# A change to a kernel

A Trainium2 kernel in raw Bass. Each change is traced through the code before it is run; then its result is given, and at the end why.

## The inputs

From the reference program:

~~~python
D_MODEL = 1024
BATCH = 1
SEQ = 512
DEPTH = 1
CHUNK = 64
D_RNN = 1024
RNN_BLOCKS = 16
RNN_BLOCK_DIM = D_RNN // RNN_BLOCKS
CONV_WIDTH = 4
LRU_C = 8.0
N_HEADS = 16
N_KV_HEADS = 4
HEAD_DIM = 64
D_ATTN = N_HEADS * HEAD_DIM
D_KV = N_KV_HEADS * HEAD_DIM
IDX_HEADS = 8
IDX_DIM = 64
TOPK_MAX = 256
D_FF = 4 * D_MODEL
N_BRANCHES = 2
EPS = 1e-6
SPLITS = (D_RNN, D_RNN, D_ATTN, D_KV, D_KV, IDX_HEADS * IDX_DIM, IDX_DIM, IDX_HEADS, N_BRANCHES * D_MODEL)
D_IN = D_RNN + D_RNN + D_ATTN + D_KV + D_KV + IDX_HEADS * IDX_DIM + IDX_DIM + IDX_HEADS + N_BRANCHES * D_MODEL
MEM_LEN = 256
GLA_HEADS = 4
GLA_DK = 64
GLA_DV = 128
GLA_RANK = 16
GLA_TAU = 16.0
GLA_CHUNK = 64
SWA_HEADS = 8
SWA_KV_HEADS = 2
SWA_DH = 64
WINDOW = 128
REL_BUCKETS = 32
REL_MAX_DIST = 128
CROSS_HEADS = 4
CROSS_DH = D_MODEL // CROSS_HEADS
D_FF_2 = 2816
CONV_WIDTH_2 = 3
GLA_KW = GLA_HEADS * GLA_DK
GLA_VW = GLA_HEADS * GLA_DV
SWA_QW = SWA_HEADS * SWA_DH
SWA_KVW = SWA_KV_HEADS * SWA_DH
def setup_inputs(seed=0):
    out = dict(first_inputs(seed))
    for name, value in second_inputs(seed + 1).items():
        if name != "x":
            out[name + "_2"] = value
    return out
def setup_inputs(seed=0):
    import zlib
    import numpy as np
    out = dict(_drawn_inputs(seed))
    spreads = {}
    factors = {'norm1_w': 3.591,
     'rg_ba': 8.0,
     'rg_bx': 8.0,
     'q_norm_w': 8.0,
     'k_norm_w': 8.0,
     'idx_k_norm_w': 6.307,
     'gate_b': 8.0,
     'norm2_w': 2.814,
     'norm_mix_2': 4.761,
     'b_alpha_2': 3.636,
     'gla_gain_2': 8.0,
     'sinks_2': 45.048,
     'norm_cross_2': 8.0,
     'norm_mem_2': 8.0,
     'norm_ffn_2': 15.76,
     'conv_b_2': 32.405,
     'norm_final_2': 8.076}
    for name, (base, spread) in spreads.items():
        noise = np.random.default_rng([zlib.crc32(name.encode()), seed]).standard_normal(out[name].shape)
        drawn = base * np.exp(spread * noise) if base else spread * noise
        out[name] = __import__('jax').numpy.asarray(drawn.astype(out[name].dtype))
    for name, factor in factors.items():
        out[name] = (out[name] * factor).astype(out[name].dtype)
    return out
~~~

## The kernel

This version passes the check below. Parts that the changes do not touch are left out, as marked.

~~~python
from contextlib import ExitStack
import numpy as np
import concourse.bass as bass
from concourse import mybir
F32 = mybir.dt.float32
F32R = mybir.dt.float32r
BF16 = mybir.dt.bfloat16
I32 = mybir.dt.int32
ALU = mybir.AluOpType
ACT = mybir.ActivationFunctionType
AX = mybir.AxisListType.X
ds = bass.ds
P = 128
T = 512
D = 1024
KT = D // P
QT = T // P
MEM = 256
EPS = 1e-6
SLOTS = 4
J_IK = 0
J_IQ = 1
J_K = 5
J_V = 7
J_Q = 9
J_RNN = 17
J_MIX = 33
J_G1 = 49
J_OA = 57
J_OUT = 65
J_FF = 73
J_IN2 = 137
J_OUT2 = 156
J_QC = 164
J_MEM = 172
J_OC = 188
J_FF2 = 196
FF2_GROUPS = (8, 8, 6)
J_END = J_FF2 + 2 * sum(FF2_GROUPS) + 8 * len(FF2_GROUPS)
assert J_END % SLOTS == 0
VEC = {}
NVEC = 0
# ... lines 43 to 48 left out
UNSEEN = -2.0e38
TAKEN = -3.0e38
TOP_K = 128
SEL_ROWS = 32
Y_ATT = 9
MASKED = -1.0e30
GELU_A = 0.7978845608028654
GELU_B = 0.044715
class Steps:
    def __init__(self, eng, sem):
        self.eng, self.sem, self.n, self.more = eng, sem, 0, 0
    def did(self, ins):
        ins.then_inc(self.sem, 1)
        self.n += 1
    def wait(self):
        self.eng.wait_ge(self.sem, self.more + self.n)
    def enter(self, i, per):
        self.more = self.more + i * per
        return self.n
    def leave(self, began, count, per, more):
        assert self.n - began == per, (self.n - began, per)
        self.n, self.more = began + per * count, more
def heads_of_tile(t):
    return (t, 4 + t) if t < 4 else (4 + t, 8 + t)
def build(nc, w_all, x_t, mem_t, vecs, consts, sel_c, rg_w, consts2, row_table, out):
    with ExitStack() as ctx:
        def sb(name, shape, dt=F32):
            return ctx.enter_context(nc.sbuf_tensor(name, shape, dt))
        def sem(name):
            return ctx.enter_context(nc.semaphore(name))
# ... lines 79 to 98 left out
        sq = sb("sq", [P, 2, T])
        acc = sb("acc", [P, T])
        row = acc
        rstd = sb("rstd", [P, T])
        arena = sb("arena", [P, 38, T])
        x = arena[:, 30:38, :]
        def tiles(i, n=1):
            return arena[:, i:i + n, :]
        def flat(ap):
            return ap.rearrange("p a b -> p (a b)")
        p1 = tiles(0, 17)
        score = tiles(17, 3)
        kz = tiles(20, 4)
        vz = tiles(24, 4).rearrange("p g (t c) -> p g t c", c=P)
        keep = flat(tiles(28, 2)).bitcast(BF16).rearrange("p (t c) -> p t c", c=T)
        ikz = tiles(30, 2)
        rel = tiles(32, 2)
        q_raw = tiles(9, 8)
        y_att = tiles(Y_ATT, 8)
        prob = tiles(30, 4)
        prob_t = tiles(34, 4)
        q_now = tiles(17, 2)
        mix = tiles(0, 8)
        gate = arena[:, 19, :]
        sg1 = tiles(20, 8)
        act_t = tiles(0, 2)
        act_s = tiles(2, 2)
        PAD = 8
        rx = [flat(tiles(32, 2))[:, 0:PAD + T], flat(tiles(34, 2))[:, 0:PAD + T]]
        rg = [arena[:, 0, :], arena[:, 1, :]]
        rc = [arena[:, 2, :], arena[:, 3, :]]
# ... lines 130 to 134 left out
        in2 = tiles(0, 19)
        in2_tile = [12] + list(range(12)) + list(range(13, 19))
        c2 = flat(tiles(27, 2))
        w_alpha = c2[:, 0:256]
        rel_rows = c2[:, 256:384]
        bucket = c2[:, 384:768]
        g_qd = tiles(19, 4)
        g_ki = tiles(23, 2)
        g_ke = tiles(25, 2).rearrange("p a b -> p (a b)").rearrange("p (t c) -> p t c", c=256)
        g_bc = tiles(27, 2)
        g_e = arena[:, 29, :]
        g_vt = [arena[:, i, :].rearrange("p (t c) -> p t c", c=P) for i in (27, 28, 29, 0)]
        g_st = flat(tiles(4, 4)).rearrange("p (a n c) -> p a n c", a=2, c=P)
        g_at = [arena[:, i, :] for i in (1, 2, 3, 12)]
        g_o = tiles(23, 4)
        s_kz = tiles(2, 2)
        s_vz = tiles(17, 2).rearrange("p g (t c) -> p g t c", c=P)
        s_bias = flat(tiles(4, 4)).rearrange("p (h c) -> p h c", c=256)
        s_toep = flat(tiles(19, 4)).rearrange("p (h c) -> p h c", c=256)
        s_p = [flat(tiles(i, 2)).rearrange("p (n c) -> p n c", c=256) for i in (19, 21)]
        s_pt = [flat(tiles(i, 2)).rearrange("p (n c) -> p n c", c=P) for i in (27, 0)]
        s_y = tiles(13, 4)
        row_sb = arena[:, 29, :]
        c_q = tiles(0, 8)
        c_k = flat(tiles(8, 4)).rearrange("p (k c) -> p k c", c=MEM)
        c_v = flat(tiles(12, 4)).rearrange("p (e c) -> p e c", c=D)
        c_p = [flat(tiles(i, 2)).rearrange("p (n c) -> p n c", c=MEM) for i in (22, 24)]
        c_pt = [tiles(20, 2), tiles(26, 2)]
        c_vt = flat(tiles(16, 4)).rearrange("p (k c) -> p k c", c=MEM)
        memx = flat(tiles(20, 4)).rearrange("p (k c) -> p k c", c=MEM)
        rstd_m = arena[:, 28, 0:MEM]
# ... lines 166 to 170 left out
        job_ps = [ctx.enter_context(nc.psum_tensor(f"job{i}", [P, T], F32)) for i in range(2)]
        s_ps = [ctx.enter_context(nc.psum_tensor(f"score{i}", [P, T], F32)) for i in range(3)]
        t_ps = [ctx.enter_context(nc.psum_tensor(f"turn{i}", [P, T], F32)) for i in range(2)]
        o_ps = ctx.enter_context(nc.psum_tensor("o", [P, T], F32))
# ... lines 175 to 178 left out
        SEMS = {}
        def s(name):
            if name not in SEMS:
                SEMS[name] = sem(name)
            return SEMS[name]
        def vcol(name, i=0, n=1):
            if isinstance(i, int):
                return vec[:, VEC[name] + i:VEC[name] + i + n]
            return vec[:, ds(i + VEC[name], n)]
        def at(t, i):
            return t[:, i, :] if isinstance(i, int) else flat(t[:, ds(i, 1), :])
        block = ctx.enter_context(nc.Block())
        @block.sync
        def _(sp):
            for sl in range(SLOTS):
                if sl >= 1:
                    sp.wait_ge(x_landed[sl], 16)
                sp.dma_start(raw[:, sl], w_all[sl]).then_inc(raw_landed[sl], 16)
            with sp.Fori(1, J_END // SLOTS) as i:
                for sl in range(SLOTS):
                    sp.wait_ge(s("lo_ready"), i * SLOTS + (sl + 1 - SLOTS))
                    sp.dma_start(raw[:, sl], w_all[ds(i * SLOTS + sl, 1)].rearrange("a p c -> p (a c)")).then_inc(
                        raw_landed[sl], 16)
        @block.gpsimd
        def _(pool):
            nc.gpsimd.memset(rbuf[:], 0.0).then_inc(s("zeroed"), 1)
            with pool.Fori(0, J_END // SLOTS) as i:
                for sl in range(SLOTS):
                    pool.wait_ge(s("hi_ready"), i * SLOTS + (sl + 1))
                    nc.gpsimd.tensor_tensor(w_lo[:, sl], raw[:, sl], w_hi[:, sl].bitcast(F32),
                                            ALU.subtract).then_inc(s("lo_ready"), 1)
# ... lines 210 to 220 left out
        def stat_cols(c):
            return {2: rbuf[:, :, 0:20], 5: rbuf[:, :, 0:8], 7: rbuf[:, 0:2, 0:2]}.get(c, rbuf[:, :, 0:2])
        @block.tensor
        def _(pe):
            mm, tp = nc.tensor.matmul, nc.tensor.transpose
            def block_of(k, kts, hi, lo, n=T, last=7):
                sl, ps = k % SLOTS, job_ps[k % 2]
                for kt in kts:
                    c = slice(kt * P, kt * P + P)
                    mm(ps[:, 0:n], w_hi[:, sl, c], hi[:, kt, 0:n], start=kt == 0, stop=False)
                    mm(ps[:, 0:n], w_hi[:, sl, c], lo[:, kt, 0:n], start=False, stop=False)
                    ins = mm(ps[:, 0:n], w_lo[:, sl, c], hi[:, kt, 0:n], start=False, stop=kt == last)
                return ins
            def open_job(k, m=0):
                pe.wait_ge(s("lo_ready"), 4 * m + (k + 1))
                if not (isinstance(m, int) and k + 4 * m < 2):
                    pe.wait_ge(s("job_taken"), 4 * m + (k - 1))
            def job(k, hi, lo, m=0, n=T, last=7, tiles_ready=None):
                open_job(k, m)
                if tiles_ready is None:
                    block_of(k, range(last + 1), hi, lo, n, last).then_inc(s("job_done"), 1)
                    return
                counts, base = tiles_ready
                for kt in range(last + 1):
                    pe.wait_ge(counts, base + kt + 1)
                    ins = block_of(k, [kt], hi, lo, n, last)
                ins.then_inc(s("job_done"), 1)
            def sum_stat(src, col, rhs):
                for t in range(QT):
                    ins = mm(sums[:, t, col:col + 2], src[:, t * P:t * P + P], rhs, start=True, stop=True)
                return ins
            def turn_stat(c):
                pe.wait_ge(s("st_inv"), c + 1)
                for t in range(QT):
                    ins = tp(s_ps[2][:, t * P:t * P + P], rbuf[:, t, :], ident)
                ins.then_inc(s("st_turn"), 1)
            def spread(t, ps):
                return mm(ps, sel[:, t, :], row[0:SEL_ROWS, :], start=True, stop=True)
            def norm_stat(c, n):
                pe.wait_ge(s("acc_done"), 8 * n + 8)
                sum_stat(acc, 0, ones2).then_inc(s("st_sum"), 1)
            def norm_spread(c, k=None, hi=None, lo=None, n=T):
                if k is not None:
                    open_job(k)
                    block_of(k, range(0, 4), hi, lo, n)
                turn_stat(c)
                if k is not None:
                    block_of(k, range(4, 6), hi, lo, n)
                pe.wait_ge(s("st_row"), c + 1)
                spread(0, t_ps[0][:]).then_inc(s("norm_spread"), 1)
                if k is not None:
                    block_of(k, range(6, 8), hi, lo, n).then_inc(s("job_done"), 1)
# ... lines 273 to 281 left out
            for t in range(QT):
                ins = tp(t_ps[1][:, t * P:t * P + P], p1[:, 0, t * P:t * P + P], ident)
            ins.then_inc(s("iw_turned"), 1)
            pe.wait_ge(s("st_row"), 2)
            pe.wait_ge(s("rstd_ready"), 1)
            spread(0, t_ps[0][:]).then_inc(s("qk_spread"), 1)
            job(J_IQ + 3, a_hi, a_lo)
            job(J_K, a_hi, a_lo)
            job(J_K + 1, a_hi, a_lo)
            pe.wait_ge(s("ik_landed"), 16)
            pe.wait_ge(s("job_taken"), 5)
            for n in range(24):
                t, h = 1 + n // 8, n % 8
                if n >= 3:
                    pe.wait_ge(s("idx_relu"), n - 2)
                mm(s_ps[n % 3][:, 0:P * (t + 1)], p1[:, J_IQ + h // 2, t * P:t * P + P],
                   ikz[:, h % 2, 0:P * (t + 1)], start=True, stop=True).then_inc(s("idx_mm"), 1)
            job(J_V, a_hi, a_lo)
            job(J_V + 1, a_hi, a_lo)
            pe.wait_ge(s("qk_sq"), 2)
            sum_stat(sq[:, 1], 0, halves).then_inc(s("qk_sum"), 1)
            with pe.Fori(0, 2) as i:
                for k in range(4):
                    job(J_Q + k, a_hi, a_lo, m=i)
                    pe.wait_ge(s("qk_sq"), 4 * i + (k + 3))
                    for t in range(QT):
                        ins = mm(o_ps[:, ds(i * 8 + (t * 32 + 2 * k + 2), 2)], sq[:, k % 2, t * P:t * P + P],
                                 halves, start=True, stop=True)
                    ins.then_inc(s("qk_sum"), 1)
            turn_v = [t_ps[0], t_ps[1]]
            pe.wait_ge(s("iw_ready"), 1)
            for c in range(2):
# ... lines 314 to 323 left out
            for n in range(10):
                if n >= 4:
                    pe.wait_ge(s("qk_normed"), n - 3)
                spread(n, (t_ps + s_ps)[n % 4][:]).then_inc(s("qk_spread"), 1)
            def rnn_gates(u, i):
                pe.wait_ge(s("conv_done"), i * 2 + (u + 1))
                pe.wait_ge(s("rgw_landed"), (i + 1) * 16)
                for c in range(2):
                    ins = mm(rnn_ps[u][c][:], rgw[:, u, c * P:c * P + P], rc[u], start=True, stop=True)
                ins.then_inc(s("rnn_mm"), 1)
            def rnn_body(i, ahead):
                job(J_RNN + 2, a_hi, a_lo, m=i)
                job(J_RNN + 3, a_hi, a_lo, m=i)
                rnn_gates(0, i)
                if ahead:
                    job(J_RNN + 4, a_hi, a_lo, m=i)
                    rnn_gates(1, i)
                    job(J_RNN + 5, a_hi, a_lo, m=i)
# ... lines 342 to 345 left out
            def head(kvt, i, hh):
# ... lines 347 to 350 left out
                def scores(qt, ps):
                    w = P * (qt + 1)
                    mm(ps[:, 0:w], identb[:], keep[:, qt, 0:w], start=True, stop=False)
                    mm(ps[:, 0:w], q_now[:, u, qt * P:qt * P + P], kz[:, 2 * kvt + half, 0:w],
                       start=False, stop=True).then_inc(s("att_mm"), 1)
                if half == 0:
                    pe.wait_ge(s("q_copied"), i * 2 + (kvt * 4 + u + 1))
# ... lines 358 to 399 left out
            def jobs8(k, hi, lo, m=0, tiles_ready=None, n=T, last=7):
                with pe.Fori(0, 2) as i:
                    for c in range(4):
                        job(k + c, hi, lo, m=i + m, n=n, last=last, tiles_ready=tiles_ready if c == 0 else None)
# ... lines 404 to 420 left out
            def in2_jobs(first, n):
                for k in range(J_IN2 + first, J_IN2 + first + n):
                    job(k, b_hi, b_lo)
# ... lines 424 to 427 left out
            pe.wait_ge(s("c2_landed"), 16)
            pe.wait_ge(s("job_taken"), J_IN2 + 1)
            mm(s_ps[2][:, 0:384], rel_rows, bucket, start=True, stop=True).then_inc(s("rel_mm"), 1)
            for c in range(2):
                ins = mm(s_ps[c][:], w_alpha[:, c * P:c * P + P], in2[:, 12, :], start=True, stop=True)
            ins.then_inc(s("gla_z"), 1)
            in2_jobs(3, 7)
            pe.wait_ge(s("job_taken"), J_IN2 + 9)
            for h in range(4):
                if h == 2:
# ... lines 438 to 450 left out
            def gla_products(h):
                for t in range(QT):
                    c = slice(t * P, t * P + P)
                    ins = mm((s_ps + s_ps)[h][:, c], g_ki[:, h // 2, c], g_qd[:, h, c], start=True, stop=True)
                ins.then_inc(s("gla_att"), 1)
# ... lines 456 to 489 left out
            for h in range(4):
# ... lines 491 to 493 left out
                ins = sum_stat(sq[:, h % 2], 2 * h, ones2)
                ins.then_inc(s("st_sum") if h == 3 else s("go_sum"), 1)
            pe.wait_ge(s("job_taken"), J_OUT2)
            for t in range(QT):
                ins = tp(t_ps[0][:, t * P:t * P + P], in2[:, 18, t * P:t * P + P], ident)
            ins.then_inc(s("sv_turned"), 1)
            def bias_band(c):
                mm(t_ps[(c + 1) % 2][:], flip, s_toep[:, 2 * c:2 * c + 2, :], start=True, stop=True).then_inc(
                    s("bias_mm"), 1)
            def go_spread(h):
                spread(h, job_ps[h % 2][:]).then_inc(s("go_spread"), 1)
            pe.wait_ge(s("toep_landed"), 16)
            bias_band(0)
            turn_stat(5)
            pe.wait_ge(s("swa_values"), 1)
            bias_band(1)
            for c in (2, 3):
                pe.wait_ge(s("bias_ready"), c - 1)
                bias_band(c)
            banks = ((s_ps[0], s_ps[1]), (s_ps[2], o_ps))
            def swa_scores(n):
                t, half = n // 2, n % 2
                if n >= 2:
                    pe.wait_ge(s("swa_s"), n - 1)
                for b in range(QT):
                    k0 = max(b - 1, 0) * P
                    c0 = b % 2 * 256 + (P if b == 0 else 0)
                    ins = mm(banks[n % 2][b // 2][:, c0:b % 2 * 256 + 256], in2[:, 13 + t, b * P:b * P + P],
                             s_kz[:, half, k0:(b + 1) * P], start=True, stop=True)
                ins.then_inc(s("swa_mm"), 1)
            pe.wait_ge(s("swa_keys"), 1)
            swa_scores(0)
            pe.wait_ge(s("st_row"), 6)
            go_spread(0)
            go_spread(1)
            swa_scores(1)
            for h in (2, 3):
                pe.wait_ge(s("go_normed"), h - 1)
                go_spread(h)
            for n in range(8):
                t, half = n // 2, n % 2
                pe.wait_ge(s("swa_prob"), n + 1)
                if n >= 1:
                    pe.wait_ge(s("swa_pt"), 2 * n)
                for c in range(2):
                    for b in (2 * c, 2 * c + 1):
                        for e in range(2):
                            if b == 0 and e == 0:
                                continue
                            ins = tp(t_ps[c][:, (b % 2 * 2 + e) * P:(b % 2 * 2 + e + 1) * P],
                                     s_p[n % 2][:, b, e * P:e * P + P], ident)
                    ins.then_inc(s("swa_turn"), 1)
                if n < 6:
                    swa_scores(n + 2)
                pe.wait_ge(s("swa_pt"), 2 * n + 2)
                if n == 0:
                    pe.wait_ge(s("go_normed"), 4)
                if half == 0 and t >= 2:
                    pe.wait_ge(s("swa_out"), t - 1)
                for b in range(QT):
                    for e in range(2):
                        if b == 0 and e == 0:
                            continue
                        ins = mm(job_ps[t % 2][:, b * P:b * P + P], s_vz[:, half, b - 1 + e, :],
                                 s_pt[n % 2][:, 2 * b + e, :], start=half == 0 and b == 0,
                                 stop=half == 1 and b == 3 and e == 1, skip_group_check=True)
                ins.then_inc(s("swa_pv"), 1)
            pe.wait_ge(s("swa_out"), 4)
            jobs8(J_OUT2, a_hi, a_lo, tiles_ready=(s("y2lo_ready"), 0))
# ... lines 563 to 579 left out
            def cross_scores(c):
                if c >= 2:
                    pe.wait_ge(s("cr_exp"), 4 * (c - 1))
                for q in range(QT):
                    for e in range(2):
                        ins = mm(banks[c % 2][q // 2][:, q % 2 * 256:q % 2 * 256 + 256],
                                 c_q[:, 2 * c + e, q * P:q * P + P], c_k[:, 2 * c + e, :],
                                 start=e == 0, stop=e == 1)
                ins.then_inc(s("cr_mm"), 1)
# ... lines 589 to 648 left out
        def _(act):
            fn = nc.scalar.activation
            def split(k, m=0):
                sl = k % SLOTS
                act.wait_ge(raw_landed[sl], 16 * m + 16 * (k // SLOTS + 1))
                if not (isinstance(m, int) and k + 4 * m < SLOTS):
                    act.wait_ge(s("job_done"), 4 * m + (k - 3))
                fn(w_hi[:, sl], raw[:, sl], ACT.Copy).then_inc(s("hi_ready"), 1)
            def root(c):
                act.wait_ge(s("st_ms"), c + 1)
                fn(stat_cols(c), stat_cols(c), ACT.Sqrt).then_inc(s("st_root"), 1)
            def rows(c):
                act.wait_ge(s("st_turn"), c + 1)
                fn(row[:], s_ps[2][:], ACT.Copy).then_inc(s("st_row"), 1)
            def take_rstd(n, dst=None, w=T):
                act.wait_ge(s("norm_spread"), n)
                fn(rstd[:] if dst is None else dst, t_ps[0][:, 0:w], ACT.Copy).then_inc(s("rstd_ready"), 1)
            def square_tile(n, f, src):
                if 8 * n + f >= 2:
                    act.wait_ge(s("acc_done"), max(8 * n + f - 1, 1))
                fn(sq[:, f % 2, :], src, ACT.Square).then_inc(s("sq_ready"), 1)
            def prep(n, f, name, hi):
                square_tile(n, f, x[:, f, :])
                fn(hi[:, f, :], x[:, f, :], ACT.Copy, scale=vcol(name, f)).then_inc(s("xhi_ready"), 1)
            def load_x():
                for c in range(4):
                    act.dma_start(x[:, 2 * c:2 * c + 2, :],
                                  x_t[2 * c:2 * c + 2].rearrange("k p t -> p k t")).then_inc(x_landed[c], 16)
# ... lines 677 to 680 left out
            act.wait_ge(s("vec_landed"), 16)
            fn(small[:, 0:8], vcol("lam", 0, 8), ACT.Abs).then_inc(s("lam_step"), 1)
            act.wait_ge(s("lam_step"), 1)
            fn(small[:, 0:8], small[:, 0:8], ACT.Exp, scale=-1.0).then_inc(s("lam_step"), 1)
            act.wait_ge(s("lam_step"), 2)
            fn(small[:, 0:8], small[:, 0:8], ACT.Ln, bias=1.0).then_inc(s("lam_step"), 1)
            for f in range(8):
                act.wait_ge(x_landed[f // 2], 16)
                fn(a_hi[:, f, :], x[:, f, :], ACT.Copy, scale=vcol("norm1", f)).then_inc(s("xhi_ready"), 1)
                if f == 0:
                    split(0)
# ... lines 692 to 696 left out
            split(4)
            rows(0)
            take_rstd(1)
            split(5)
            act.wait_ge(s("job_taken"), 1)
            act.wait_ge(s("acc_done"), 8)
            fn(sq[:, 0, :], p1[:, 0, :], ACT.Square).then_inc(s("qk_sq"), 1)
            split(6)
            root(1)
            rows(1)
            act.wait_ge(s("iw_turned"), 1)
            fn(iw, t_ps[1][:].rearrange("p (t c) -> p t c", c=P)[:, :, 64:72], ACT.Copy,
               scale=float((64 ** -0.5) * (8 ** -0.5))).then_inc(s("iw_ready"), 1)
            split(7)
            act.wait_ge(s("ik_normed"), 1)
            act.dma_start(ikz[64:128, 1, :], ikz[0:64, 0, :]).then_inc(s("ik_landed"), 16)
            split(8)
            split(9)
            for n in range(24):
                t = 1 + n // 8
                act.wait_ge(s("idx_mm"), n + 1)
                if n >= 2:
                    act.wait_ge(s("idx_acc"), n - 1)
                fn(rel[:, n % 2, 0:P * (t + 1)], s_ps[n % 3][:, 0:P * (t + 1)], ACT.Relu).then_inc(s("idx_relu"), 1)
                if n == 12:
                    act.wait_ge(s("job_taken"), J_K + 1)
                    fn(sq[:, 1, :], p1[:, J_K, :], ACT.Square).then_inc(s("qk_sq"), 1)
            split(10)
            act.wait_ge(s("job_taken"), J_K + 2)
            fn(sq[:, 0, :], p1[:, J_K + 1, :], ACT.Square).then_inc(s("qk_sq"), 1)
            split(11)
            with act.Fori(0, 2) as i:
                for c in range(4):
                    split(J_Q + 3 + c, i)
                    act.wait_ge(s("job_taken"), i * 4 + (J_Q + c + 1))
                    act.wait_ge(s("qk_sum"), i * 4 + (c + 1))
                    fn(sq[:, (c + 1) % 2, :], at(p1, i * 4 + (J_Q + c)), ACT.Square).then_inc(s("qk_sq"), 1)
            act.wait_ge(s("kv_zeroed"), 2)
            for c in range(2):
# ... lines 736 to 743 left out
            def conv_head(u, i):
                act.wait_ge(s("job_taken"), i * 4 + (J_RNN + 2 * u + 1))
                f = i * 2 + u
                fn(rc[u], rx[u][:, PAD:PAD + T], ACT.Identity, scale=vcol("conv_w", f + 24),
                   bias=vcol("conv_b", f)).then_inc(s("conv_head"), 1)
            def gelu_square(u, i):
                act.wait_ge(s("job_taken"), i * 4 + (J_RNN + 2 * u + 2))
                fn(sq[:, u, :], rg[u], ACT.Square).then_inc(s("gelu_sq"), 1)
            def rnn_decay(u, i):
                f, n = i * 2 + u, i * 2 + (u + 1)
                act.wait_ge(s("rnn_mm"), n)
                fn(rr[u], rnn_ps[u][0][:], ACT.Tanh, scale=0.5, bias=half_ba_at(f)).then_inc(s("act_step"), 1)
                fn(ri[u], rnn_ps[u][1][:], ACT.Tanh, scale=0.5, bias=half_bx_at(f)).then_inc(s("rnn_tanh"), 1)
                act.wait_ge(s("rnn_tanh"), n)
                fn(ra[u], rr[u], ACT.Exp, scale=half_lam_at(f), bias=half_lam_at(f)).then_inc(s("act_step"), 1)
                fn(rr[u], rr[u], ACT.Tanh, scale=neg_half_lam_at(f), bias=neg_half_lam_at(f)).then_inc(
                    s("rnn_a"), 1)
            def scol(c0, f):
                return small[:, ds(f + c0, 1)]
            def half_lam_at(f):
                return scol(16, f)
            def neg_half_lam_at(f):
                return scol(24, f)
            def half_ba_at(f):
                return scol(32, f)
            def half_bx_at(f):
                return scol(40, f)
# ... lines 771 to 794 left out
            def q_copy(tile):
                for u in range(2):
                    fn(q_now[:, u, :], at(q_raw, tile + u), ACT.Copy).then_inc(s("q_copied"), 1)
# ... lines 798 to 803 left out
            def two_pairs(kvt, i):
                for hh in range(4):
# ... lines 806 to 824 left out
                    else:
                        act.wait_ge(s("att_pv"), i * 4 + (n + 2))
                        fn(at(arena, f + Y_ATT), o_ps[:], ACT.Copy).then_inc(s("att_out"), 1)
            with act.Fori(0, 2) as i:
                two_pairs(0, i)
# ... lines 830 to 852 left out
            def ff_hidden(c, g, i):
                n = g * 8 + i * 4 + (c + 1)
                act.wait_ge(s("job_taken"), g * 16 + i * 4 + (J_FF + c + 1))
                fn(act_s[:, c % 2, :], act_t[:, c % 2, :], ACT.Square).then_inc(s("ff_sq"), 1)
                fn(at(a_hi, i * 4 + c), act_t[:, c % 2, :], ACT.Square).then_inc(s("fhi_ready"), 1)
# ... lines 858 to 956 left out
            def bias_copy(c):
                act.wait_ge(s("bias_mm"), c + 1)
                fn(s_bias[:, 2 * c:2 * c + 2, :], t_ps[(c + 1) % 2][:].rearrange("p (h c) -> p h c", c=256),
                   ACT.Copy).then_inc(s("bias_ready"), 1)
# ... lines 961 to 969 left out
            def swa_exp(n):
                t, half = n // 2, n % 2
                head = t + 4 * half
                act.wait_ge(s("swa_max"), n + 1)
                fn(w_snk[half], w_max[half], ACT.Exp, bias=vcol("sinks", head)).then_inc(s("swa_exp"), 1)
                for b in range(QT):
                    fn(s_p[half][:, b, :], s_p[half][:, b, :], ACT.Exp, bias=w_max[half][:, b:b + 1],
                       accum_out=w_sum[half][:, b:b + 1]).then_inc(s("swa_exp"), 1)
            def swa_probabilities(n):
                half = n % 2
                act.wait_ge(s("swa_inv"), n + 1)
                for b in range(QT):
                    ins = fn(s_p[half][:, b, :], s_p[half][:, b, :], ACT.Copy, scale=w_inv[half][:, b:b + 1])
                ins.then_inc(s("swa_prob"), 1)
# ... lines 984 to 1003 left out
            for f in range(8):
                fn(a_hi[:, f, :], g_o[:, f, :] if f < 4 else s_y[:, f - 4, :], ACT.Copy).then_inc(s("y2hi"), 1)
            for f in range(8):
                split(J_OUT2 + 3 + f)
# ... lines 1008 to 1018 left out
            for f in range(8):
# ... lines 1020 to 1023 left out
                fn(sq[:, f % 2, 0:MEM], memx[:, f, :], ACT.Square).then_inc(s("memsq"), 1)
                fn(a_hi[:, f, 0:MEM], memx[:, f, :], ACT.Copy, scale=vcol("mem", f)).then_inc(s("memhi"), 1)
            split(J_MEM + 3)
            root(7)
# ... lines 1028 to 1036 left out
            def cross_exp(c):
                act.wait_ge(s("cr_max"), c + 1)
                for q in range(QT):
                    fn(c_p[c % 2][:, q, :], bank2[c % 2][q // 2][:, q % 2 * 256:q % 2 * 256 + 256], ACT.Exp,
                       bias=w_max[c % 2][:, q:q + 1], scale=1 / 16,
                       accum_out=w_sum[c % 2][:, q:q + 1]).then_inc(s("cr_exp"), 1)
            def cross_probabilities(c):
                act.wait_ge(s("cr_inv"), c + 1)
                for q in range(QT):
                    ins = fn(c_p[c % 2][:, q, :], c_p[c % 2][:, q, :], ACT.Copy, scale=w_inv[c % 2][:, q:q + 1])
                ins.then_inc(s("cr_prob"), 1)
# ... lines 1048 to 1069 left out
            def ff2_pair(p, job0, i, f, m):
                for u in range(2):
                    act.wait_ge(s("job_taken"), i * 4 + (job0 + u + 1))
                    col = i * 2 + (22 * u + p)
                    fn(f_c[u], f_u[u][:, PAD:PAD + T], ACT.Identity, scale=vcol("conv_w2", col + 88),
                       bias=vcol("conv_b2", col)).then_inc(s("f_head"), 1)
                act.wait_ge(s("f_conv"), i * 4 + (2 * m + 1))
                fn(f_s, f_c[0], ACT.Silu).then_inc(s("f_silu"), 1)
                act.wait_ge(s("f_prod"), i * 2 + (m + 1))
                fn(at(a_hi, i * 2 + f), f_h, ACT.Copy).then_inc(s("hhi_ready"), 1)
# ... lines 1080 to 1116 left out
        def _(dve):
            v = nc.vector
            st = Steps(dve, s("dve_step"))
            did, settle = st.did, st.wait
            def stt(out_, a, sc, b, op0=ALU.mult, op1=ALU.mult):
                return v.scalar_tensor_tensor(out=out_, in0=a, scalar=sc, in1=b, op0=op0, op1=op1)
            def tt(out_, a, b, op):
                return v.tensor_tensor(out_, a, b, op)
            def ts(out_, a, s1, s2=None, op0=ALU.mult, op1=ALU.bypass):
                if s2 is None:
                    return v.tensor_scalar(out_, a, s1, None, op0)
                return v.tensor_scalar(out_, a, s1, s2, op0, op1)
            def done(k, m=0):
                dve.wait_ge(s("job_done"), 4 * m + (k + 1))
            def take(k, dst, m=0, w=T, by=None):
                done(k, m)
                tt(dst, job_ps[k % 2][:, 0:w], rstd[:] if by is None else by, ALU.mult).then_inc(s("job_taken"), 1)
            def inverse(c, parts):
                dve.wait_ge(s("st_sum"), c + 1)
                for n, (dst, src, a, b) in enumerate(parts):
                    ins = ts(dst, src, a, b, ALU.mult, ALU.add)
                    if n < len(parts) - 1:
                        did(ins)
                ins.then_inc(s("st_ms"), 1)
                dve.wait_ge(s("st_root"), c + 1)
                v.reciprocal(stat_cols(c), stat_cols(c)).then_inc(s("st_inv"), 1)
            def norm_inverse(c):
                inverse(c, [(rbuf[:, :, 0:2], sums[:, :, 0:2], 1.0 / D, EPS)])
            def add_square(n, f):
                dve.wait_ge(s("sq_ready"), 8 * n + f + 1)
                if f == 0:
                    v.tensor_copy(acc[:], sq[:, 0, :]).then_inc(s("acc_done"), 1)
                else:
                    dve.wait_ge(s("acc_done"), 8 * n + f)
                    tt(acc[:], acc[:], sq[:, f % 2, :], ALU.add).then_inc(s("acc_done"), 1)
            def prep(n, f, name, hi, lo):
                add_square(n, f)
                lo_part(n, f, name, hi, lo)
            def lo_part(n, f, name, hi, lo):
                dve.wait_ge(s("xhi_ready"), 8 * n + f + 1)
                stt(lo[:, f, :], x[:, f, :], vcol(name, f), hi[:, f, :].bitcast(F32), ALU.mult,
                    ALU.subtract).then_inc(s("xlo_ready"), 1)
# ... lines 1159 to 1163 left out
                add_square(0, f)
            dve.wait_ge(s("const_landed"), 32)
            v.tensor_copy(identb[:], ident).then_inc(s("identb_ready"), 1)
            did(ts(small[:, 8:16], vcol("lam", 0, 8), -1.0, 0.0, ALU.mult, ALU.max))
            dve.wait_ge(s("lam_step"), 3)
            settle()
            did(tt(small[:, 8:16], small[:, 8:16], small[:, 0:8], ALU.add))
            settle()
            did(ts(half_lam, small[:, 8:16], -4.0))
            did(ts(neg_half_lam, small[:, 8:16], 4.0))
            did(ts(half_ba, vcol("ba", 0, 8), 0.5))
            did(ts(half_bx, vcol("bx", 0, 8), 0.5))
            ts(half_gb, vcol("gate_b", 0, 16), 0.5).then_inc(s("params_ready"), 1)
            v.memset(kz, 0.0).then_inc(s("kv_zeroed"), 1)
            v.memset(vz, 0.0).then_inc(s("kv_zeroed"), 1)
            did(v.memset(ikz, 0.0))
            dve.wait_ge(s("zeroed"), 1)
            norm_inverse(0)
            dve.wait_ge(s("rstd_ready"), 1)
            take(J_IK, p1[:, 0, :])
            take(J_IQ, p1[:, 1, :])
            take(J_IQ + 1, p1[:, 2, :])
            inverse(1, [(rbuf[:, :, 0:2], sums[:, :, 0:2], 1.0 / 64, EPS)])
            take(J_IQ + 2, p1[:, 3, :])
            dve.wait_ge(s("qk_spread"), 1)
            dve.wait_ge(s("job_taken"), 1)
            settle()
            stt(ikz[0:64, 0, :], p1[0:64, 0, :], vcol("ikn")[0:64], t_ps[0][0:64, :]).then_inc(s("ik_normed"), 1)
            for k in (J_IQ + 3, J_K, J_K + 1):
                take(k, p1[:, k, :])
            dve.wait_ge(s("iw_ready"), 1)
            for n in range(24):
                t, h = 1 + n // 8, n % 8
                w = P * (t + 1)
                dve.wait_ge(s("idx_relu"), n + 1)
                if h == 0:
                    ts(score[:, t - 1, 0:w], rel[:, n % 2, 0:w], iw[:, t, h:h + 1]).then_inc(s("idx_acc"), 1)
                else:
                    dve.wait_ge(s("idx_acc"), n)
                    stt(score[:, t - 1, 0:w], rel[:, n % 2, 0:w], iw[:, t, h:h + 1], score[:, t - 1, 0:w],
                        ALU.mult, ALU.add).then_inc(s("idx_acc"), 1)
            dve.wait_ge(s("idx_acc"), 24)
            for t in (1, 2, 3):
# ... lines 1207 to 1232 left out
            for n in range(10):
# ... lines 1234 to 1239 left out
                else:
                    q = p1[:, J_Q + n - 2, :]
                    stt(q, q, vcol("qn"), ps[:]).then_inc(s("qk_normed"), 1)
            def conv_tail(u, i):
                for j in range(3):
                    dve.wait_ge(s("conv_head"), i * 2 + (u + 1)) if j == 0 else settle()
                    ins = stt(rc[u], rx[u][:, PAD - 3 + j:PAD - 3 + j + T], vcol("conv_w", i * 2 + (u + 8 * j)),
                              rc[u], ALU.mult, ALU.add)
                    if j < 2:
                        did(ins)
                ins.then_inc(s("conv_done"), 1)
            def rnn_pair(i, ahead):
# ... lines 1252 to 1265 left out
                for u in range(2):
# ... lines 1267 to 1269 left out
                    settle()
                    stt(rt[u], rt[u], 1.0, rr[u], ALU.add, ALU.mult).then_inc(s("rnn_m"), 1)
                    dve.wait_ge(s("conv_done"), n)
                    did(stt(ri[u], ri[u], 1.0, rc[u], ALU.add, ALU.mult))
# ... lines 1274 to 1278 left out
                for u in range(2):
# ... lines 1280 to 1284 left out
                    settle()
                    stt(rt[u], sq[:, u, :], 0.5, rr[u]).then_inc(s("rnn_y"), 1)
                for u in range(2):
                    n = i * 2 + (u + 1)
# ... lines 1289 to 1303 left out
            for kvt in range(2):
                with dve.Fori(0, 2) as i:
                    began = st.enter(i, 20)
                    for hh in range(4):
                        n, half, f = kvt * 8 + hh, hh % 2, i * 2 + (kvt * 4 + hh // 2)
                        order = (3, 1, 0, 2)
                        def row_max(e):
                            qt = order[e]
                            w, ps = P * (qt + 1), (s_ps[2], s_ps[1], s_ps[2], s_ps[0])[qt]
                            dve.wait_ge(s("att_mm"), i * 16 + (4 * n + e + 1))
                            v.tensor_reduce(nmax[:, qt:qt + 1], ps[:, 0:w], AX, ALU.max,
                                            negate=True).then_inc(s("att_max"), 1)
                        def probabilities(e):
                            qt = order[e]
                            w = P * (qt + 1)
                            dve.wait_ge(s("att_exp"), i * 16 + (4 * n + e + 1))
                            did(v.reciprocal(rinv[:, qt:qt + 1], rsum[:, qt:qt + 1]))
                            settle()
                            ts(prob[:, qt, 0:w], prob[:, qt, 0:w], rinv[:, qt:qt + 1]).then_inc(s("att_prob"), 1)
# ... lines 1323 to 1349 left out
            with dve.Fori(0, 2) as i:
                began = st.enter(i, 0)
                for c in range(4):
# ... lines 1353 to 1355 left out
                    dve.wait_ge(s("sg_ready"), n)
                    stt(at(sg1, f), at(sg1, f), 1.0, job_ps[(J_OA + c) % 2][:], ALU.add, ALU.mult).then_inc(
                        s("job_taken"), 1)
                    dve.wait_ge(s("job_taken"), i * 4 + (J_OA + c + 1))
# ... lines 1360 to 1364 left out
            def add_to_x(k, f):
                done(k)
                tt(x[:, f, :], x[:, f, :], job_ps[k % 2][:], ALU.add).then_inc(s("job_taken"), 1)
                dve.wait_ge(s("job_taken"), k + 1)
# ... lines 1369 to 1372 left out
            def ff_hidden(c, g, i):
                n = g * 8 + i * 4 + (c + 1)
                k, m = J_FF + c, g * 4 + i
                done(k, m)
                if not (isinstance(g, int) and g == 0 and i == 0 and c < 2):
                    dve.wait_ge(s("fhi_ready"), g * 8 + i * 4 + (c - 1))
                stt(act_t[:, c % 2, :], job_ps[k % 2][:], 0.0, rstd[:], ALU.max, ALU.mult).then_inc(
                    s("job_taken"), 1)
                dve.wait_ge(s("fhi_ready"), n)
                tt(at(a_lo, i * 4 + c), act_s[:, c % 2, :], at(a_hi, i * 4 + c).bitcast(F32),
                   ALU.subtract).then_inc(s("flo_ready"), 1)
            def ff_down(c, g, i):
                done(J_FF + 8 + c, g * 4 + i)
                xf = at(x, i * 4 + c)
                tt(xf, xf, job_ps[(J_FF + c) % 2][:], ALU.add).then_inc(s("job_taken"), 1)
# ... lines 1388 to 1409 left out
            def take_in2(first, n=1):
                for k in range(first, first + n):
                    take(J_IN2 + k, in2[:, in2_tile[k], :])
# ... lines 1413 to 1415 left out
            for c in range(2):
                ts(g_bc[:, c, :], s_ps[c][:], vcol("b_alpha", c), 0.0, ALU.add, ALU.min).then_inc(
                    s("z_min"), 1)
            take_in2(3)
# ... lines 1420 to 1440 left out
            for c in range(2):
                take_in2(6 + c)
                dve.wait_ge(s("gla_exp"), 3 * c + 1) if c == 0 else dve.wait_ge(s("gk_end"), 1)
                bc8 = g_bc[:, c, :].rearrange("p (n c) -> p n c", c=64)
                tt(sq[:, 1, :].rearrange("p (n c) -> p n c", c=64),
# ... lines 1446 to 1460 left out
            for h in range(4):
# ... lines 1462 to 1464 left out
                v.copy_predicated(g_at[h].rearrange("p (t c) -> p t c", c=P),
                                  in_chunk.bitcast(I32).unsqueeze(1).to_broadcast([P, QT, P]),
                                  (s_ps + s_ps)[h][:].rearrange("p (t c) -> p t c", c=P)).then_inc(
                    s("at_ready"), 1)
            dve.wait_ge(s("gla_dec"), 1)
# ... lines 1470 to 1473 left out
                    settle()
                if n in (2, 4, 6):
                    take_in2(12 + n // 2)
                for h in range(4):
                    r = slice(64 * (h % 2), 64 * (h % 2) + 64)
                    new, add = g_st[r, h // 2, n + 1, :], t_ps[n % 2][r, h * P:h * P + P]
                    if n == 0:
                        ins = v.tensor_copy(new, add)
                    else:
                        ins = stt(new, g_st[r, h // 2, n, :], g_dec[r, h // 2, n:n + 1], add, ALU.mult, ALU.add)
                    if h < 3:
                        did(ins)
                ins.then_inc(s("state_taken"), 1)
            take_in2(16, 3)
            dve.wait_ge(s("go_ready"), 4)
            did(v.memset(s_kz, 0.0))
            settle()
            did(v.tensor_copy(s_kz[0:64, 0, :], in2[0:64, 17, :]))
            v.tensor_copy(s_kz[64:128, 1, :], in2[64:128, 17, :]).then_inc(s("swa_keys"), 1)
            inverse(5, [(rbuf[:, :, 0:8], sums[:, :, 0:8], 1.0 / P, EPS)])
            dve.wait_ge(s("sv_turned"), 1)
            dve.wait_ge(s("swa_keys"), 1)
            v.memset(s_vz, 0.0).then_inc(s("swa_zero"), 1)
            def go_norm(h):
                dve.wait_ge(s("go_spread"), h + 1)
                did(stt(g_o[:, h, :], g_o[:, h, :], vcol("gla"), job_ps[h % 2][:]))
                dve.wait_ge(s("gr_silu"), h + 1)
                settle()
                tt(g_o[:, h, :], g_o[:, h, :], in2[:, 8 + h, :], ALU.mult).then_inc(s("go_normed"), 1)
            dve.wait_ge(s("bias_ready"), 4)
            for u in range(2):
                did(v.memset(s_p[u][:, 0, 0:P], MASKED))
            banks = ((s_ps[0], s_ps[1]), (s_ps[2], o_ps))
            def swa_max(n):
                t, half = n // 2, n % 2
                head, pp, bank = t + 4 * half, s_p[half], banks[half]
                dve.wait_ge(s("swa_mm"), n + 1)
                if n >= 2:
                    dve.wait_ge(s("swa_turn"), 2 * (n - 1))
# ... lines 1513 to 1516 left out
                stt(pp[:, 2:4, :], bank[1][:].rearrange("p (b c) -> p b c", c=256), 0.125,
                    bias.unsqueeze(1).to_broadcast([P, 2, 256]), ALU.mult, ALU.add).then_inc(s("swa_s"), 1)
                settle()
                dve.wait_ge(s("swa_s"), n + 1)
                did(v.tensor_reduce(w_max[half], pp, AX, ALU.max))
                settle()
                ts(w_max[half], w_max[half], vcol("sinks", head), -1.0, ALU.max, ALU.mult).then_inc(
                    s("swa_max"), 1)
            def swa_inverse(n):
                half = n % 2
                dve.wait_ge(s("swa_exp"), 5 * n + 5)
                did(tt(w_inv[half], w_sum[half], w_snk[half], ALU.add))
                settle()
                v.reciprocal(w_inv[half], w_inv[half]).then_inc(s("swa_inv"), 1)
# ... lines 1531 to 1567 left out
            def cross_max(c):
                dve.wait_ge(s("cr_mm"), c + 1)
                for b in range(2):
                    did(v.tensor_reduce(w_max[c % 2][:, 2 * b:2 * b + 2],
                                        banks[c % 2][b][:].rearrange("p (q c) -> p q c", c=MEM), AX, ALU.max))
                settle()
                ts(w_max[c % 2], w_max[c % 2], -1.0 / 16).then_inc(s("cr_max"), 1)
            def cross_inverse(c):
                dve.wait_ge(s("cr_exp"), 4 * c + 4)
                v.reciprocal(w_inv[c % 2], w_sum[c % 2]).then_inc(s("cr_inv"), 1)
# ... lines 1578 to 1596 left out
            def ff2_pair(p, job0, i, f, m):
                for u in range(2):
                    take(job0 + u, f_u[u][:, PAD:PAD + T], m=i)
                    dve.wait_ge(s("job_taken"), i * 4 + (job0 + u + 1))
                    for j in range(2):
                        dve.wait_ge(s("f_head"), i * 4 + (2 * m + u + 1)) if j == 0 else settle()
                        ins = stt(f_c[u], f_u[u][:, PAD - 2 + j:PAD - 2 + j + T],
                                  vcol("conv_w2", i * 2 + (44 * j + 22 * u + p)), f_c[u], ALU.mult, ALU.add)
# ... lines 1605 to 1639 left out
            for f in range(8):
                stt(o_out[:, f, :], x[:, f, :], vcol("final", f), rstd[:]).then_inc(s("out_ready"), 1)
def pack(w, cols=None):
    k, c = w.shape
    if c % P:
        w = np.concatenate([w, np.zeros((k, P - c % P), w.dtype)], axis=1)
    return w.reshape(k // P, P, -1, P).transpose(2, 1, 0, 3).reshape(-1, P, k)
def columns(a):
    return a.reshape(-1, P).T
def interleave(a, b):
    return np.stack([a, b], axis=1).reshape((-1,) + a.shape[1:])
# ... lines 1651 to 1726 left out
def kernel(**inputs):
    import concourse.bacc as bacc
    from concourse.bass_utils import run_bass_kernel_spmd
    nc = bacc.Bacc("TRN2", target_bir_lowering=False, num_devices=1)
    arrays = {k: np.ascontiguousarray(v) for k, v in layout({k: np.asarray(v) for k, v in inputs.items()}).items()}
    args = {k: nc.dram_tensor(k, v.shape, F32, kind="ExternalInput").ap() for k, v in arrays.items()}
    row_table = nc.dram_tensor("row_table", (8, 384), F32, kind="Internal").ap()
    out = nc.dram_tensor("out_t", (KT, P, T), F32, kind="ExternalOutput").ap()
    build(nc, row_table=row_table, out=out, **args)
    r = run_bass_kernel_spmd(nc, [arrays], core_ids=[0])
    y = np.asarray(r.results[0]["out_t"])
    return np.ascontiguousarray(y.reshape(D, T).T)[None]
~~~

## The check

Each version is built for the chip and then run in the instruction-level simulator with its race detector on. The run must end, and the outputs must be finite and agree with the reference within bounds. A version can fail by a data race, a semaphore race, a deadlock, NaN or inf, wrong values, a read of memory that it has not written, or a refusal by the build. The simulator fills memory that was never written with NaN and refuses most reads of bytes that still belong to an earlier tile.

## Change 1, to the kernel above

~~~diff
--- before.py
+++ after.py
@@ -111,7 +111,7 @@
         kz = tiles(20, 4)
         vz = tiles(24, 4).rearrange("p g (t c) -> p g t c", c=P)
         keep = flat(tiles(28, 2)).bitcast(BF16).rearrange("p (t c) -> p t c", c=T)
-        ikz = tiles(30, 2)
+        ik_rows = arena[:, 30, :]
         rel = tiles(32, 2)
         q_raw = tiles(9, 8)
         y_att = tiles(Y_ATT, 8)
@@ -147,7 +147,7 @@
         g_st = flat(tiles(4, 4)).rearrange("p (a n c) -> p a n c", a=2, c=P)
         g_at = [arena[:, i, :] for i in (1, 2, 3, 12)]
         g_o = tiles(23, 4)
-        s_kz = tiles(2, 2)
+        s_k = arena[:, 2, :]
         s_vz = tiles(17, 2).rearrange("p g (t c) -> p g t c", c=P)
         s_bias = flat(tiles(4, 4)).rearrange("p (h c) -> p h c", c=256)
         s_toep = flat(tiles(19, 4)).rearrange("p (h c) -> p h c", c=256)
@@ -294,8 +294,9 @@
                 t, h = 1 + n // 8, n % 8
                 if n >= 3:
                     pe.wait_ge(s("idx_relu"), n - 2)
-                mm(s_ps[n % 3][:, 0:P * (t + 1)], p1[:, J_IQ + h // 2, t * P:t * P + P],
-                   ikz[:, h % 2, 0:P * (t + 1)], start=True, stop=True).then_inc(s("idx_mm"), 1)
+                r = slice(64 * (h % 2), 64 * (h % 2) + 64)
+                mm(s_ps[n % 3][:, 0:P * (t + 1)], p1[r, J_IQ + h // 2, t * P:t * P + P],
+                   ik_rows[r, 0:P * (t + 1)], start=True, stop=True).then_inc(s("idx_mm"), 1)
             job(J_V, a_hi, a_lo)
             job(J_V + 1, a_hi, a_lo)
             pe.wait_ge(s("qk_sq"), 2)
@@ -511,22 +512,27 @@
                 pe.wait_ge(s("bias_ready"), c - 1)
                 bias_band(c)
             banks = ((s_ps[0], s_ps[1]), (s_ps[2], o_ps))
-            def swa_scores(n):
+            def swa_block(n, b):
                 t, half = n // 2, n % 2
-                if n >= 2:
-                    pe.wait_ge(s("swa_s"), n - 1)
+                r = slice(64 * half, 64 * half + 64)
+                k0 = max(b - 1, 0) * P
+                c0 = b % 2 * 256 + (P if b == 0 else 0)
+                return mm(banks[half][b // 2][:, c0:b % 2 * 256 + 256], in2[r, 13 + t, b * P:b * P + P],
+                          s_k[r, k0:(b + 1) * P], start=True, stop=True)
+            def swa_scores(t):
+                if t >= 1:
+                    pe.wait_ge(s("swa_s"), 2 * t)
                 for b in range(QT):
-                    k0 = max(b - 1, 0) * P
-                    c0 = b % 2 * 256 + (P if b == 0 else 0)
-                    ins = mm(banks[n % 2][b // 2][:, c0:b % 2 * 256 + 256], in2[:, 13 + t, b * P:b * P + P],
-                             s_kz[:, half, k0:(b + 1) * P], start=True, stop=True)
+                    ins = swa_block(2 * t, b)
+                    if b == QT - 1:
+                        ins.then_inc(s("swa_mm"), 1)
+                    ins = swa_block(2 * t + 1, b)
                 ins.then_inc(s("swa_mm"), 1)
             pe.wait_ge(s("swa_keys"), 1)
             swa_scores(0)
             pe.wait_ge(s("st_row"), 6)
             go_spread(0)
             go_spread(1)
-            swa_scores(1)
             for h in (2, 3):
                 pe.wait_ge(s("go_normed"), h - 1)
                 go_spread(h)
@@ -543,8 +549,8 @@
                             ins = tp(t_ps[c][:, (b % 2 * 2 + e) * P:(b % 2 * 2 + e + 1) * P],
                                      s_p[n % 2][:, b, e * P:e * P + P], ident)
                     ins.then_inc(s("swa_turn"), 1)
-                if n < 6:
-                    swa_scores(n + 2)
+                if half == 1 and n < 6:
+                    swa_scores(t + 1)
                 pe.wait_ge(s("swa_pt"), 2 * n + 2)
                 if n == 0:
                     pe.wait_ge(s("go_normed"), 4)
@@ -709,7 +715,7 @@
                scale=float((64 ** -0.5) * (8 ** -0.5))).then_inc(s("iw_ready"), 1)
             split(7)
             act.wait_ge(s("ik_normed"), 1)
-            act.dma_start(ikz[64:128, 1, :], ikz[0:64, 0, :]).then_inc(s("ik_landed"), 16)
+            act.dma_start(ik_rows[64:128, :], ik_rows[0:64, :]).then_inc(s("ik_landed"), 16)
             split(8)
             split(9)
             for n in range(24):
@@ -1176,7 +1182,6 @@
             ts(half_gb, vcol("gate_b", 0, 16), 0.5).then_inc(s("params_ready"), 1)
             v.memset(kz, 0.0).then_inc(s("kv_zeroed"), 1)
             v.memset(vz, 0.0).then_inc(s("kv_zeroed"), 1)
-            did(v.memset(ikz, 0.0))
             dve.wait_ge(s("zeroed"), 1)
             norm_inverse(0)
             dve.wait_ge(s("rstd_ready"), 1)
@@ -1188,7 +1193,7 @@
             dve.wait_ge(s("qk_spread"), 1)
             dve.wait_ge(s("job_taken"), 1)
             settle()
-            stt(ikz[0:64, 0, :], p1[0:64, 0, :], vcol("ikn")[0:64], t_ps[0][0:64, :]).then_inc(s("ik_normed"), 1)
+            stt(ik_rows[0:64, :], p1[0:64, 0, :], vcol("ikn")[0:64], t_ps[0][0:64, :]).then_inc(s("ik_normed"), 1)
             for k in (J_IQ + 3, J_K, J_K + 1):
                 take(k, p1[:, k, :])
             dve.wait_ge(s("iw_ready"), 1)
@@ -1486,10 +1491,8 @@
                 ins.then_inc(s("state_taken"), 1)
             take_in2(16, 3)
             dve.wait_ge(s("go_ready"), 4)
-            did(v.memset(s_kz, 0.0))
-            settle()
-            did(v.tensor_copy(s_kz[0:64, 0, :], in2[0:64, 17, :]))
-            v.tensor_copy(s_kz[64:128, 1, :], in2[64:128, 17, :]).then_inc(s("swa_keys"), 1)
+            dve.wait_ge(s("job_taken"), J_IN2 + 18)
+            v.tensor_copy(s_k, in2[:, 17, :]).then_inc(s("swa_keys"), 1)
             inverse(5, [(rbuf[:, :, 0:8], sums[:, :, 0:8], 1.0 / P, EPS)])
             dve.wait_ge(s("sv_turned"), 1)
             dve.wait_ge(s("swa_keys"), 1)
~~~

### Trace

1. Hunks in order.
 - `ikz` (tiles 30, 31) becomes `ik_rows` (tile 30).
 - `s_kz` (tiles 2, 3) becomes `s_k` (tile 2).
 - Index matmuls use 64 partitions `r` of `p1` and `ik_rows`, into `s_ps[n % 3]`.
 - `swa_scores(t)` issues two heads interleaved into `s_ps[0]`, `s_ps[1]` and `s_ps[2]`, `o_ps`. Its wait becomes `swa_s >= 2t`.
 - `swa_scores(1)` disappears after `go_spread(1)`.
 - The loop call becomes `if half == 1 and n < 6: swa_scores(t + 1)`.
 - The ACT DMA copies rows 0:64 of tile 30 to rows 64:128.
 - The `ikz` memset and its `did` go.
 - The `ik_normed` write targets `ik_rows[0:64]`.
 - The `s_kz` memset and two half copies become a wait `job_taken >= J_IN2 + 18` and one copy.

2. Are the index operands legal and written? For h=1, `r` is 64:128 for both `p1[r, J_IQ]` and `ik_rows[r]`, so both start at partition 64. The Trainium skill's TensorE page allows row tiles at starts 0/32/64/96. Rows 0:64 come from the `stt` that increments `ik_normed`; rows 64:128 come from the DMA, behind `act.wait_ge(s("ik_normed"), 1)`. The tensor engine waits `ik_landed` 16. Every byte read is written. The old second operand was zero outside the same 64 rows, so the sum is the same.

3. Can two row tiles write one bank together? n=0,1,2 go to `s_ps[0]`, `s_ps[1]`, `s_ps[2]`. n=3 (row tile 64) returns to `s_ps[0]` after n=0 (row tile 0), behind `idx_relu >= 1`. n=12 waits for 10, which covers n=9; n=23 waits for 21, which covers n=20. The relu reads the earlier product, so that product is complete. The PSUM page's row-tile hazard is closed by `pe.wait_ge(s("idx_relu"), n - 2)`.

4. Does removing `did(v.memset(ikz, 0.0))` break a count? `Steps.n` is a build-time tally and `settle` waits for that tally, so one fewer `did` lowers both sides. It sits outside every `enter`/`leave` pair. Tile 30 was x[0]; its scaling reads are tracked by `xhi_ready`, and `lo_part` reads it on the vector queue ahead of the instructions that the `settle()` before the `stt` waits for. The DMA comes after `ik_normed`, which is later on that queue. Nothing new is exposed.

5. Is `s_k` valid? `in2_tile` is [12, 0..11, 13..18], so entry 17 is tile 17 and its take raises `job_taken` to `J_IN2 + 18`. `take_in2(16, 3)` has already issued entries 16, 17 and 18, so the wait can be met. Tile 2 was `g_at[1]`; `go_ready >= 4` is still waited for. The memset of `s_vz`, which covers tile 17, follows `swa_keys >= 1`. Tile 3 is not read as keys any more. This copy is sound.

6. Banks inside `swa_scores(0)`. Order: (0,b0) `s_ps[0]` cols 128:256, (1,b0) `s_ps[2]`; (0,b1) `s_ps[0]` 256:512, (1,b1) `s_ps[2]`; (0,b2) `s_ps[1]`, (1,b2) `o_ps`; (0,b3), (1,b3) likewise. Row tile 0 always uses the first pair and row tile 64 the second. `swa_mm` becomes 1 after (0,b3) and 2 after (1,b3). The TensorE page states that matmuls complete in program order, so both counts are sound. For t=1 the wait is `swa_s >= 2`, heads 0 and 1 read; for t=3 it is 6. Bank reuse is covered.

7. What guarded the second pair at its first use? `swa_scores(1)` stood after `pe.wait_ge(s("st_row"), 6)`. Now head 1 writes `s_ps[2]` before that wait, while `turn_stat(5)` wrote `s_ps[2]` and `rows(5)` reads it on ACT. The remaining waits are `swa_values`, `bias_ready >= 2` and `swa_keys`. `swa_keys` precedes `inverse(5)`, so it does not cover the read. `bias_ready >= 2` covers it only if `rows(5)` stands before `bias_copy(1)` on ACT, whose queue is FIFO. The lines that place `rows(5)` are left out. The explicit guard is lost; a substitute may exist. This stays open as a possible race.

8. `o_ps`: whatever earlier reader there is of the sums for statistic 5, `turn_stat(5)` waits `st_inv >= 6`, and DVE raises that after its reads of `sums`. If `sums` lies in `o_ps`, that wait closes it.

9. The loop by hand.
 - Before: at n=0 the tensor engine waited `swa_prob >= 1`, transposed, then issued head 2, so `swa_mm` 3 needed only probability 0.
 - Now: at n=0, half is 0 and no scores are issued. The engine waits `swa_pt >= 2` and `go_normed >= 4`, and does the value product. At n=1 it waits `swa_prob >= 2` and `swa_pt >= 2`, transposes, and only then issues heads 2 and 3.
 - So `swa_mm` 3 needs probability 1, which needs `swa_inverse(1)` (ACT waits `swa_inv >= 2`), which needs `swa_exp(1)`.
 - In the middle, head 4 was behind probability 2 and is now behind probability 3. Last, head 6 was behind probability 4 and is now behind probability 5.

10. Can the vector and scalar streams accept that? `swa_max(2)` waits `swa_mm >= 3`. If DVE places `swa_max(2)` before `swa_inverse(1)`, then DVE waits for head 2's scores, the tensor engine waits for `swa_prob` 2, and ACT waits for `swa_inv` 2 behind DVE: a closed cycle. If ACT places `swa_exp(2)` before `swa_probabilities(1)`, `swa_exp(2)` waits `swa_max >= 3` and the cycle closes there as well. The call order in both streams is left out, and no hunk alters either stream's order. The printed design points to lookahead: `s_p`, `w_max`, `w_sum` and `w_inv` are doubled by half; `swa_max(n)` guards itself with `swa_turn >= 2 * (n - 1)`, the turn of head n-2; scores were issued two heads early. One head of lookahead, maximum n+1 before inverse n, is enough to hang. Only an order with `swa_inverse(1)` before `swa_max(2)` and `swa_probabilities(1)` before `swa_exp(2)` survives.

11. Does `swa_s >= 2` itself hang? It needs `swa_max(0)` and `swa_max(1)`, whose scores are both issued at the start. It does not.

12. Weighing. Operand rules, key copies, row-tile banks and counts close. Two places remain: the early write of `s_ps[2]` without `st_row`, which a FIFO order on ACT may cover, and score production moved one head later while the consumers' streams keep their order. The second contradicts the two-buffer lookahead visible in the printed waits, and ranks first. The forecast is a hang in the sliding-window loop at head 2, with a pass possible if the unseen streams run without lookahead, and the `s_ps[2]` race as the lesser alternative.

Verdict before the run: it deadlocks (chance of passing: 36 in 100).

### Result

The version passed the check. It also gave the right result on a Trainium2 chip.

## Why change 1 passed

A near version failed with a data race:

~~~text
RaceCondition: Single-core race (core 0)
READ(arena) without proper synchronization with prior op WRITE(arena) which is DVE instruction #819, but this READ is only synchronized with DVE instructions through #818.
Prior Instruction I-10054 : DVE TensorTensor wait:S[job_done]>=155 out=[dt.float32@arena_set+8704:[[19456, 128], [1, 512]]] in=[dt.float32@job0_set:[[512, 128], [1, 512]], dt.float32@rstd_set:[[512, 128], [1, 512]]] op=AluOpType.mult  update:S[job_taken]++1
Current Instruction I-10058 : DVE TensorCopy wait:S[go_ready]>=4 out=[dt.float32@arena_set+1024:[[19456, 128], [1, 512]]] in=[dt.float32@arena_set+8704:[[19456, 128], [1, 512]]]  update:S[swa_keys]++1
~~~

From that version to this one:

~~~diff
--- before.py
+++ after.py
@@ -1492,4 +1492,5 @@
             take_in2(16, 3)
             dve.wait_ge(s("go_ready"), 4)
+            dve.wait_ge(s("job_taken"), J_IN2 + 18)
             v.tensor_copy(s_k, in2[:, 17, :]).then_inc(s("swa_keys"), 1)
             inverse(5, [(rbuf[:, :, 0:8], sums[:, :, 0:8], 1.0 / P, EPS)])
~~~

The easiest place to break is the key copy `v.tensor_copy(s_k, in2[:, 17, :])`. It reads tile 17, which the same Vector queue has just written in `take_in2(16, 3)`.

Entry 17 is job 137 + 17 = 154. Its take waits `job_done` 155, and it raises `job_taken` to 155, which is `J_IN2 + 18`. The added `dve.wait_ge(s("job_taken"), J_IN2 + 18)` therefore waits for exactly that write.

The near version lacks only this line, and its message names the pair. I-10054 waits `job_done` 155 and writes arena offset 8704 = 17 × 512. I-10058 waits only `go_ready` and reads the same offset into 1024 = 2 × 512, which is `s_k`. The read was synchronized through DVE #818, while the write is #819.

In the earlier kernel, `did(v.memset(s_kz, 0.0))` and `settle()` stood between take and copy. That waited on a later Vector instruction, so it likely covered the take too; removing the memset together with its `settle()` removed the cover.

The deciding rule is in the Trainium skill's VectorE page: the DRAIN does not make a same-engine read after write safe, and AWS's compiler treats such a pair as needing a semaphore. The page also says that one intervening Vector instruction removed the stale read it measured. Here the take of entry 18 stands between write and read, and the race detector still refuses the pair without a wait. The chip result belongs to the version with the wait. The near version on a chip is not run.

The trace in hindsight. Step 10 went wrong. From doubled buffers and `swa_turn >= 2 * (n - 1)` it inferred that `swa_max(2)` precedes `swa_inverse(1)`. That wait names the turn of head n-2: it permits such lookahead without establishing it. The step itself named a surviving order, yet step 12 ranked the hang first. Step 9's counts are right, and the pass shows that the streams accept them.

The trace should have kept the hang as undecided, since the printed waits of `swa_max` and `swa_inverse` fit either order.

Step 5 reached the deciding copy, named the take whose raise the wait is for, and rightly called the copy sound. It did not say that the wait is necessary: that takes 16, 17 and 18 were "already issued" would not by itself order a Vector read after them. It never asked what the removed `settle()` had ordered, although the diff prints both lines.

Step 7's second suspicion, `s_ps[2]` without `st_row`, was not reported by the race detector in the passing version. Likely `rows(5)` precedes `bias_copy(1)` on ACT.

To carry over. When an edit removes a Vector instruction together with its `settle()`, check whether that wait also ordered a later Vector read after an earlier Vector write, and find the semaphore wait that now does so.
